# A change to a kernel

A Trainium2 kernel in raw Bass. Each change is traced through the code before it is run; then its result is given, and at the end why.

## The inputs

From the reference program:

~~~python
D_MODEL = 1024
BATCH = 1
SEQ = 256
DEPTH = 2
N_HEADS = 16
HEAD_DIM = D_MODEL // N_HEADS
D_FF = 4 * D_MODEL
N_A_LAYERS = DEPTH // 2
N_B_LAYERS = DEPTH - N_A_LAYERS
MOBA_BLOCK = 256
MOBA_TOPK = 3
MOBA_Q_CHUNK = 16
FOX_Q_BLOCK = 128
RMS_EPS = 1e-6
NEG_INF = -1e30
DEPTH_2 = 1
EXPAND = 2
D_MIX = EXPAND * D_MODEL
D_SSD = D_MIX // 2
D_MLA = D_MIX - D_SSD
SSD_HEAD_DIM = 64
SSD_HEADS = D_SSD // SSD_HEAD_DIM
SSD_GROUPS = 2
SSD_HPG = SSD_HEADS // SSD_GROUPS
SSD_STATE = 128
CONV_WIDTH = 4
CHUNK = 128
MLA_HEADS = 8
QK_NOPE = 64
QK_ROPE = 32
QK_DIM = QK_NOPE + QK_ROPE
V_HEAD = D_MLA // MLA_HEADS
Q_LORA = 384
KV_LORA = 256
ROPE_THETA = 10000.0
Q_BLOCK = 128
D_FF_2 = 2816
N_MOD = 9
EPS = 1e-6
D_CONV = D_SSD + 2 * SSD_GROUPS * SSD_STATE
IN_WIDTHS = (D_SSD, D_SSD, SSD_GROUPS * SSD_STATE, SSD_GROUPS * SSD_STATE,
             SSD_HEADS, Q_LORA, KV_LORA, QK_ROPE)
D_IN_PROJ = sum(IN_WIDTHS)
IN_SPLITS = tuple(int(v) for v in np.cumsum(IN_WIDTHS)[:-1])
def setup_inputs(seed=0):
    out = dict(first_inputs(seed))
    for name, value in second_inputs(seed + 1).items():
        if name != "x":
            out[name + "_2"] = value
    return out
def setup_inputs(seed=0):
    import zlib
    import numpy as np
    out = dict(_drawn_inputs(seed))
    spreads = {}
    factors = {'attn_norm': 8.0,
     'kv_norm': 8.0,
     'mlp_norm': 3.275,
     'final_norm': 2.708,
     'conv_b_2': 7.442,
     'd_skip_2': 7.442,
     'ssd_norm_w_2': 3.302,
     'q_norm_w_2': 8.0,
     'kv_norm_w_2': 3.142,
     'mla_norm_w_2': 3.257,
     'norm_ffn2_2': 3.438}
    for name, (base, spread) in spreads.items():
        noise = np.random.default_rng([zlib.crc32(name.encode()), seed]).standard_normal(out[name].shape)
        drawn = base * np.exp(spread * noise) if base else spread * noise
        out[name] = __import__('jax').numpy.asarray(drawn.astype(out[name].dtype))
    for name, factor in factors.items():
        out[name] = (out[name] * factor).astype(out[name].dtype)
    return out
~~~

## The kernel

This version passes the check below. Parts that the changes do not touch are left out, as marked.

~~~python
from contextlib import ExitStack
import numpy as np
import concourse.bass as bass
from concourse import mybir
ALU = mybir.AluOpType
ACT = mybir.ActivationFunctionType
AX_X = mybir.AxisListType.X
F32 = mybir.dt.float32
F32R = mybir.dt.float32r
I32 = mybir.dt.int32
U32 = mybir.dt.uint32
P = 128
S = 256
TT = S // P
D = 1024
CT = D // P
H = 16
# ... lines 18 to 34 left out
AW = UNIT // CT
RING = 3
U_QK = 0
U_V = U_QK + 2 * D // AW
U_WO0 = U_V + 4
U_MLP0 = U_WO0 + 4
# ... lines 41 to 43 left out
U_Q = U_VS + 4
U_WO1 = U_Q + D // AW
# ... lines 46 to 58 left out
CHUNK0 = {"mlp0": 0, "mlp1": CH1, "ffn1": 2 * CH1, "ffn2": 2 * CH1 + CH2}
MLP_BODY = 3
FFN_BODY = 2
STAGES = ["attn0", "o0", "mlp0", "kv", "q", "o1", "mlp1", "ffn1", "mix", "lat", "mla", "ssd", "ffn2"]
PAIRS = {s: 3 if s == "lat" else 4 for s in STAGES}
PAIR0 = {s: sum(PAIRS[r] for r in STAGES[:i]) for i, s in enumerate(STAGES)}
TR_STAGES = [s for s in STAGES if s not in ("q", "o0", "o1")]
TR0 = {s: sum(PAIRS[r] for r in TR_STAGES[:i]) for i, s in enumerate(TR_STAGES)}
TR0["q"] = TR0["kv"]
NORMS = ["attn0", "mlp0", "kv", "mlp1", "final", "ffn1", "mix", "ffn2", "out"]
TBANK = [4, 6, 5, 7]
ROWS_A = [("attn_norm", 16), ("mlp_norm", 16), ("kv_norm", 8), ("norm_ffn1_2", 8), ("norm_mix_2", 8),
          ("norm_ffn2_2", 8), ("ssd_norm_w_2", 8), ("mla_norm_w_2", 8), ("q_norm_w_2", 3), ("kv_norm_w_2", 2),
          ("c_2", 8), ("conv_b_2", 12)]
ROWS_B = [("b_ada_2", 72), ("conv_w_2", 48)]
COL_A = {n: sum(k for _, k in ROWS_A[:i]) for i, (n, _) in enumerate(ROWS_A)}
# ... lines 75 to 80 stand in the diff
    with ExitStack() as ctx:
        def sb(name, shape, dt=F32):
            return ctx.enter_context(nc.sbuf_tensor(name, shape, dt))
# ... lines 84 to 90 left out
        ah = sb("ah", [P, CT, S], F32R)
        al = sb("al", [P, CT, S], F32R)
        bh = sb("bh", [P, CT, S], F32R)
        bl = sb("bl", [P, CT, S], F32R)
# ... lines 95 to 99 left out
        nB = sb("nB", [P, D])
        ident = sb("ident", [P, P])
        identr = sb("identr", [P, P], F32R)
        maskq = sb("maskq", [P, P], F32R)
        maskt = sb("maskt", [P, P], F32R)
        cum = sb("cum", [P, S])
        dist = sb("dist", [P, SEG])
        vA = sb("vA", [P, NA])
        vB = sb("vB", [P, NB])
        wf = sb("wf", [P, CT, H])
        wfh = sb("wfh", [P, CT, H], F32R)
        wfl = sb("wfl", [P, CT, H], F32R)
        hb = sb("hb", [P, 4, H])
        modT = sb("modT", [P, 3, 24])
        mgain = sb("mgain", [P, 3, CT])
        cact = sb("cact", [P, CT])
# ... lines 116 to 127 left out
        posi = sb("posi", [P, TT], I32)
        ps = ctx.enter_context(nc.psum_tensor("ps", [P, 8, 512], F32))
# ... lines 130 to 135 left out
        st = stage[:]
        qT = st[:, 0:2048].rearrange("p (c n) -> p c n", c=CT)
        kT = st[:, 2048:4096].rearrange("p (c n) -> p c n", c=CT)
        vt = st[:, 4096:6144].rearrange("p (t n) -> p t n", t=TT)
        aslot = st[:, 6144:8192].rearrange("p (b c n) -> p b c n", b=2, c=CT)
        aacc = st[:, 8192:11264].rearrange("p (j n) -> p j n", j=ADA_TILES)
        rows = aacc
        z = st[:, 0:2048].rearrange("p (t n) -> p t n", t=TT)
        xsT = st[:, 2048:4096].rearrange("p (c n) -> p c n", c=CT)
        xdt = st[:, 2048:4096].rearrange("p (t n) -> p t n", t=TT)
        tail = st[:, 4096:4096 + TT * TAILW].rearrange("p (t n) -> p t n", t=TT)
        xs = st[:, 4096:6144].rearrange("p (t n) -> p t n", t=TT)
        vm = st[:, 6144:8192].rearrange("p (t n) -> p t n", t=TT)
        qtok = st[:, 8192:9728].rearrange("p (t n) -> p t n", t=TT)
        ktok = st[:, 9728:11264].rearrange("p (t n) -> p t n", t=TT)
        qTm = st[:, 8192:10240].rearrange("p (h n) -> p h n", h=HM)
# ... lines 152 to 158 stand in the diff
        nac = sm[:, 7, :].rearrange("p (t h) -> p t h", t=TT)
        def conv_buf(u):
            return wflat[:, 512 * (u % 2):512 * (u % 2) + 512].rearrange("p (q n) -> p q n", q=2)
        def conv_w(tap, c):
            j = COL_B["conv_w_2"] + 12 * tap + c
            return vB[:, j:j + 1]
# ... lines 165 to 169 left out
        rows_landed = sem("rows_landed")
        small_landed = sem("small_landed")
        nb_landed = sem("nb_landed")
        const = sem("const")
        rows_T = sem("rows_T")
        vecs = sem("vecs")
# ... lines 176 to 178 left out
        tr_done = sem("tr_done")
# ... lines 180 to 204 left out
        cact_done = sem("cact_done")
# ... lines 206 to 208 left out
        mod_done = sem("mod_done")
        diag_done = sem("diag_done")
        gate_ps = sem("gate_ps")
        gate_done = sem("gate_done")
# ... lines 213 to 261 left out
        def tiles(w):
            return w.rearrange("(c p) n -> p c n", p=P)
# ... lines 264 to 270 left out
        win = tiles(g["w_in_2"][0])
        uq = tiles(g["w_uq_2"][0])
        ukv = tiles(g["w_ukv_2"][0])
        wout = tiles(g["w_out_2"][0])
        ada = tiles(g["w_ada_2"][0])
# ... lines 276 to 279 left out
        def bank(b, n=512):
            return ps[:, b, 0:n]
        def banks(b, n):
            return ps[:].rearrange("p b n -> p (b n)")[:, 512 * b:512 * b + n]
        QK_UNITS = [*range(U_QK, U_V), *range(U_K, U_VS), *range(U_Q, U_WO1)]
        TOK_END = [U_WO0, U_Q, U_Z, U_UQ]
        RES_END = [U_MLP0, U_K, U_MLP1, U_FFN1, U_TAIL, U_FFN2, U_END]
        def up_end(n0, i, j, per, body):
            first = n0 + (1 if per == 2 else 2)
            later = n0 + per * j + (0 if per == 2 else 1)
            return (first if j == 0 else later) if isinstance(i, int) else i * (per * body) + later
        def qk_bank(m):
            return 4 + m % 3 if m < 8 else m % 2
        def unit_size(n):
            if U_TAIL <= n < U_Z:
                return 2 * TAILW
# ... lines 296 to 301 stand in the diff
            for t in range(TT):
                sp.dma_start(x[:, t], g["x"][0, t * P:(t + 1) * P, :]).then_inc(x_landed, 16)
            def load(n, s, src, land=None):
                kn, w = src.shape[1], src.shape[2]
                if not isinstance(n, int) or n >= RING:
                    sp.wait_ge(w_lo, n - RING + 1)
                sp.dma_start(w_view(raw, s, kn, w), src).then_inc(w_landed[s], 16)
            def a_units(n0, w, col0, count):
                for u in range(count):
                    load(n0 + u, slot(n0 + u), w[:, :, col0 + u * AW:col0 + (u + 1) * AW])
            def d_units(n0, w, k0, count, cols):
                for u in range(count):
                    load(n0 + u, slot(n0 + u), w[:, k0 + 2 * u:k0 + 2 * u + 2, cols])
            def mlp(n0, l):
                load(n0, slot(n0), up[l][:, :, 0:AW])
                for i in [0]:
                    for j in range(MLP_BODY):
                        mlp_step(n0, l, i, j)
                with sp.Fori(1, (CH1 - 1) // MLP_BODY) as i:
                    for j in range(MLP_BODY):
                        mlp_step(n0, l, i, j)
                load(n0 + N_MLP - 1, slot(n0 + N_MLP - 1), down[l][:, 2 * CH1 - 2:2 * CH1, :])
            def mlp_step(n0, l, i, j):
                n = n0 + 1 + 2 * j
                load(i * (2 * MLP_BODY) + n, slot(n), up[l][:, :, bass.ds(i * (MLP_BODY * AW) + (j + 1) * AW, AW)])
                load(i * (2 * MLP_BODY) + (n + 1), slot(n + 1), down[l][:, bass.ds(i * (2 * MLP_BODY) + 2 * j, 2), :])
            def swiglu(n0, k):
# ... lines 329 to 333 left out
                with sp.Fori(1, (CH2 - 1) // FFN_BODY) as i:
# ... lines 335 to 337 left out
            def ffn_step(n0, k, i, j):
                gate_w, up_w, down_w = ffn[k]
                n = n0 + 2 + 3 * j
                col = i * (FFN_BODY * AW) + (j + 1) * AW
# ... lines 342 to 348 stand in the diff
            mlp(U_MLP0, 0)
            a_units(U_K, wkv, 0, 4)
            d_units(U_VS, wkv, 0, 4, slice(D, 2 * D))
            a_units(U_Q, foxq, 0, 4)
            d_units(U_WO1, wo[1], 0, 4, slice(0, D))
            mlp(U_MLP1, 1)
# ... lines 355 to 362 left out
            d_units(U_OUT, wout, CT, 4, slice(0, D))
            d_units(U_OUT + 4, wout, 0, 4, slice(0, D))
            swiglu(U_FFN2, 1)
            sp.wait_ge(y_ready, 4)
            sp.dma_start(nB[:], bass.AP(g["norm_final_2"].tensor, 0, [[0, P], [1, D]])).then_inc(nb_landed, 16)
            for t in range(TT):
                sp.wait_ge(out_ready, t + 1)
                sp.dma_start(out[0, t * P:(t + 1) * P, :], x[:, t]).then_inc(stored, 16)
            sp.wait_ge(stored, 16 * TT)
        @block.gpsimd
        def _(pool):
            G = nc.gpsimd
            n = [0]
            def link(ins):
                n[0] += 1
                ins.then_inc(pstep, 1)
                pool.wait_ge(pstep, n[0])
# ... lines 380 to 403 left out
            pool.wait_ge(cact_done, 1)
            for k in range(3):
                if k:
                    pool.wait_ge(a_red, k)
                def fetch(j, b):
                    pool.dma_start(aslot[:, b], ada[:, :, bass.ds(k * 3 * D + j * P, P)]).then_inc(a_landed[b], 16)
                def tile(j, b, r):
                    pool.wait_ge(a_landed[b], 16 * (k * (ADA_TILES // 2) + 1) + r * 16)
                    base = 4 * (k * ADA_TILES + b)
                    v = aslot[:, b]
                    G.tensor_tensor(v, v, cact[:].unsqueeze(2).to_broadcast([P, CT, P]), ALU.mult).then_inc(a_sum, 1)
                    pool.wait_ge(a_sum, base + 1 + r * 8)
                    G.tensor_tensor(v[:, 0:4], v[:, 0:4], v[:, 4:8], ALU.add).then_inc(a_sum, 1)
                    pool.wait_ge(a_sum, base + 2 + r * 8)
                    G.tensor_tensor(v[:, 0:2], v[:, 0:2], v[:, 2:4], ALU.add).then_inc(a_sum, 1)
                    pool.wait_ge(a_sum, base + 3 + r * 8)
                    G.tensor_tensor(aacc[:, bass.ds(j, 1), :], v[:, 0:1], v[:, 1:2], ALU.add).then_inc(a_sum, 1)
# ... lines 421 to 430 left out
        def _(act):
# ... lines 432 to 448 left out
            def splits(upto):
                while done[0] <= upto:
                    split(done[0], slot(done[0]), unit_size(done[0]))
                    done[0] += 1
# ... lines 453 to 459 left out
            def gained(stage_name, dst, gain, shift=None, npairs=4, bank_of=TBANK, ntiles=CT):
                for j in range(npairs):
                    act.wait_ge(tr_done, TR0[stage_name] + j + 1)
                    if stage_name == "q":
                        act.wait_ge(in_ready, PAIR0["kv"] + j + 1)
                    n = min(2, ntiles - 2 * j)
                    for q in range(n):
                        c = 2 * j + q
                        src = ps[:, bank_of[j], q * S:(q + 1) * S]
                        if shift is None:
                            ins = A.activation(dst[:, c], src, ACT.Copy, scale=gain(c))
                        else:
                            ins = A.activation(dst[:, c], src, ACT.Identity, scale=gain(c), bias=shift(c))
                    ins.then_inc(in_hi, 1)
            def scale_rows(idx):
                act.wait_ge(r_ready, idx + 1)
                A.activation(xn[:, 1], x[:, 1], ACT.Copy, scale=newt[:, 2, 1:2]).then_inc(xn1_done, 1)
            def gate_copy(k, factor):
                act.wait_ge(gate_ps, k + 1)
                A.activation(gB[:, 0:512], bank(5), ACT.Copy, scale=factor)
                A.activation(gB[:, 512:D], bank(7), ACT.Copy, scale=factor).then_inc(gate_done, 1)
# ... lines 481 to 497 left out
            def p_copy(hg, h):
# ... lines 499 to 501 left out
                A.activation(pt[:, h % 2], bank(2 + h % 2, SEG), ACT.Copy).then_inc(p_copied, 1)
# ... lines 503 to 517 left out
            def tok_copy(idx, b0, dst):
                act.wait_ge(w_used, TOK_END[idx])
                A.activation(dst, banks(b0, dst.shape[1]), ACT.Copy).then_inc(tok_copied, 1)
            def chunk(cs, used_units, b, silu, buf):
# ... lines 522 to 526 left out
                if silu:
                    A.activation(hr, bank(b), ACT.Silu).then_inc(gated, 1)
                    act.wait_ge(h_sq, cs1)
                    A.activation(hh[:, buf].rearrange("p c n -> p (c n)"), hs, ACT.Copy).then_inc(h_hi, 1)
                else:
                    A.activation(hr, bank(b), ACT.Relu).then_inc(gated, 1)
                    act.wait_ge(gated, cs1)
                    A.activation(hh[:, buf].rearrange("p c n -> p (c n)"), hr, ACT.Square).then_inc(h_hi, 1)
            def mlp(n0, c0):
                def body(i):
                    for j in range(MLP_BODY):
                        chunk(i * MLP_BODY + (c0 + j), up_end(n0, i, j, 2, MLP_BODY), 4 + j, False, j)
                        for q in range(2):
                            n = n0 + 2 * j + 2 + q
                            split(n if isinstance(i, int) else (n, i), slot(n))
                body(0)
                with act.Fori(1, (CH1 - 1) // MLP_BODY) as i:
                    body(i)
                done[0] = n0 + N_MLP
                chunk(c0 + CH1 - 1, n0 + 2 * (CH1 - 1), 4, False, 0)
            def swiglu(n0, c0):
# ... lines 548 to 555 left out
                with act.Fori(1, (CH2 - 1) // FFN_BODY) as i:
                    body(i)
                done[0] = n0 + N_FFN - 1
# ... lines 559 to 584 stand in the diff
                qk_copy(m, qT if m < 4 else kT, m % 4)
# ... lines 586 to 592 stand in the diff
            scale_rows(1)
            gained("mlp0", ah, col(vA, COL_A, "mlp_norm"))
            mlp(U_MLP0, 0)
            splits(U_K + 1)
            square(2)
            scale_rows(2)
            gained("kv", ah, col(vA, COL_A, "kv_norm"))
            gained("q", bh, col(vA, COL_A, "attn_norm", CT))
# ... lines 601 to 609 left out
            A.activation(rowh[0:H], rowf[0:H], ACT.Copy).then_inc(crow_hi, 1)
            splits(U_Q + 1)
            tok_copy(1, 4, vt[:, 0])
# ... lines 613 to 619 stand in the diff
            scale_rows(3)
            gained("mlp1", ah, col(vA, COL_A, "mlp_norm", CT))
            mlp(U_MLP1, CHUNK0["mlp1"])
            splits(U_FFN1 + 1)
            square(4)
# ... lines 625 to 637 stand in the diff
            A.activation(tail[:, 0], banks(0, TAILW), ACT.Copy).then_inc(tail_act, 1)
            act.wait_ge(tail_act, 1)
            act.wait_ge(tail_dve, 1)
# ... lines 641 to 647 left out
            A.activation(aexp[:], hb[:, 2], ACT.Exp).then_inc(al_exp, 1)
# ... lines 649 to 653 left out
            for t in range(TT):
                act.wait_ge(w_used, TOK_END[3])
                ins = A.activation(z[:, t], banks(4 + 2 * t, D), ACT.Silu)
            ins.then_inc(z_done, 1)
            gained("lat", bh, lambda c: (vA[:, COL_A["q_norm_w_2"] + c:COL_A["q_norm_w_2"] + c + 1]),
# ... lines 659 to 662 left out
            for half in range(2):
                act.wait_ge(w_used, U_UKV + 1 + half)
                src = banks(4 * half, 768).rearrange("p (h n) -> p h n", h=4)
                A.activation(ktok[:, 0].rearrange("p (h n) -> p h n", h=HM)[:, 4 * half:4 * half + 4, 0:NOPE],
                             src[:, :, 0:NOPE], ACT.Copy)
                A.activation(vm[:, 0].rearrange("p (h n) -> p h n", h=HM)[:, 4 * half:4 * half + 4],
                             src[:, :, NOPE:192], ACT.Copy).then_inc(mq_tok, 1)
            splits(U_XBC + 1)
            for u in range(6):
# ... lines 672 to 682 left out
                A.activation(dst, conv_buf(u), ACT.Silu).then_inc(conv_out, 1)
# ... lines 684 to 690 left out
            heads(2 * H, HM, lambda b: bank(b, SEG), QK ** -0.5)
# ... lines 692 to 695 left out
            gained("mla", bh, col(vA, COL_A, "mla_norm_w_2"))
# ... lines 697 to 699 left out
            for h in range(H):
# ... lines 701 to 704 left out
                A.activation(tb[:, b, 0:S], bank(b, S), ACT.Exp, bias=nac[:, 0, h:h + 1])
# ... lines 706 to 712 left out
            splits(U_OUT + 3)
            gained("ssd", ah, col(vA, COL_A, "ssd_norm_w_2"))
            splits(U_FFN2 + 1)
# ... lines 716 to 721 stand in the diff
        @block.vector
        def _(dve):
            V = nc.vector
            n = [0]
            done = [0]
            def link(ins):
                n[0] += 1
                ins.then_inc(dstep, 1)
                dve.wait_ge(dstep, n[0])
# ... lines 731 to 737 left out
            def splits(upto):
                while done[0] <= upto:
                    split(done[0], slot(done[0]), unit_size(done[0]))
                    done[0] += 1
            norms = [0]
            def rstd(cols, width, ready=None):
                m, guess, y, p = (newt[:, k, 0:cols] for k in range(4))
                link(V.tensor_scalar(m, sums[:, 0:cols], 1.0 / width, EPS, ALU.mult, ALU.add))
# ... lines 746 to 764 left out
            def gained(stage_name, hi, lo, gain, shift=None, npairs=4, bank_of=TBANK, ntiles=CT):
                for j in range(npairs):
                    dve.wait_ge(in_hi, PAIR0[stage_name] + j + 1)
                    for q in range(min(2, ntiles - 2 * j)):
                        c = 2 * j + q
                        src = ps[:, bank_of[j], q * S:(q + 1) * S]
                        if shift is None:
                            ins = V.scalar_tensor_tensor(lo[:, c], src, gain(c), hi[:, c].bitcast(F32),
                                                         ALU.mult, ALU.subtract)
                        else:
                            if j >= 2 and q == 0:
                                dve.wait_ge(in_ready, PAIR0[stage_name] + j - 1)
                            ins = V.tensor_scalar(tmp2[:, j % 2, q * S:(q + 1) * S], src, gain(c), shift(c),
                                                  ALU.mult, ALU.add)
                    if shift is not None:
                        link(ins)
                        ins = V.tensor_tensor(flat(lo[:, 2 * j:2 * j + 2]), tmp2[:, j % 2],
                                              flat(hi[:, 2 * j:2 * j + 2]).bitcast(F32), ALU.subtract)
                    ins.then_inc(in_ready, 1)
# ... lines 784 to 787 left out
            def tok_copy(idx, b0, dst):
                dve.wait_ge(w_used, TOK_END[idx])
                V.tensor_copy(dst, banks(b0 + 2, dst.shape[1])).then_inc(tok_copied2, 1)
# ... lines 791 to 808 left out
            def block_heads(h0, biased_head, stage_name):
# ... lines 810 to 817 left out
                for h in range(H):
                    dve.wait_ge(scored, h0 + h + 1)
                    if biased_head:
# ... lines 821 to 823 left out
                        V.scalar_tensor_tensor(tb[:, h % 2], dist[:], slope / scale, bank(h % 2, SEG),
                                               ALU.mult, ALU.add).then_inc(biased, 1)
# ... lines 826 to 847 left out
            def residual(idx):
                for t in range(TT):
                    residual_wait(idx, t)
                    V.tensor_tensor(x[:, t], x[:, t], banks(2 * t, D), ALU.add).then_inc(x_ready, 1)
            def gated_residual(idx):
                for t in range(TT):
                    residual_wait(idx, t)
                    link(V.tensor_tensor(xn[:, t], gB[:], banks(2 * t, D), ALU.mult))
                    V.tensor_tensor(x[:, t], x[:, t], xn[:, t], ALU.add).then_inc(x_ready, 1)
            def chunk(cs, b, silu, buf):
# ... lines 858 to 860 left out
                if silu:
                    V.tensor_tensor(hs, hr, bank(b + 1), ALU.mult).then_inc(h_sq, 1)
# ... lines 863 to 867 left out
            def mlp(n0, c0):
                def body(i):
                    for j in range(MLP_BODY):
                        chunk(i * MLP_BODY + (c0 + j), 4 + j, False, j)
                        for q in range(2):
                            u = n0 + 2 * j + 2 + q
                            split(u if isinstance(i, int) else (u, i), slot(u))
                body(0)
                with dve.Fori(1, (CH1 - 1) // MLP_BODY) as i:
                    body(i)
                done[0] = n0 + N_MLP
                chunk(c0 + CH1 - 1, 4, False, 0)
# ... lines 880 to 891 left out
                splits(n0 + N_FFN - 1)
                chunk(c0 + CH2 - 1, 4, True, 0)
# ... lines 894 to 905 stand in the diff
                dve.wait_ge(gate_ps, k + 1)
                V.tensor_scalar(gB[:], banks(b0, D), factor, None, ALU.mult).then_inc(gate_done, 1)
            def log1p(k):
                dve.wait_ge(sp_exp, k)
                V.tensor_scalar(sm[:, 3], sm[:, 2], 1.0, None, ALU.add).then_inc(sp_one, 1)
                dve.wait_ge(sp_one, k)
                link(V.scalar_tensor_tensor(sm[:, 1], sm[:, 3], -1.0, sm[:, 2], ALU.add, ALU.subtract))
# ... lines 913 to 921 left out
            def gcol(name, off=0):
                return lambda c: vA[:, COL_A[name] + off + c:COL_A[name] + off + c + 1]
            norm(0)
            dve.wait_ge(rows_T, 1)
# ... lines 926 to 931 stand in the diff
            V.tensor_tensor(wfl[:], wf[:], wfh[:].bitcast(F32), ALU.subtract).then_inc(wf_done, 1)
            for m in range(8):
# ... lines 934 to 952 stand in the diff
            dve.wait_ge(f_ps, 1)
            V.tensor_copy(rowf[0:H], ps[0:H, 3, 0:S]).then_inc(f_copied, 1)
            dve.wait_ge(f_done, 1)
            link(V.tensor_tensor(by_t(sm[:, 0]), by_t(bank(3, TT * H)), hb[:, 0:1].to_broadcast([P, TT, H]), ALU.add))
# ... lines 957 to 960 left out
            dve.wait_ge(crow_ps, 1)
            V.tensor_scalar(rowf[0:H], ps[0:H, 3, 0:S], -(DH ** 0.5), None, ALU.mult).then_inc(row_f, 1)
# ... lines 963 to 974 stand in the diff
            splits(U_FFN1 + 1)
            residual(3)
            dve.wait_ge(sq_done, 2 * 4 + 2)
            dve.wait_ge(nb_landed, 16)
            r = rstd(2, D)
# ... lines 980 to 985 stand in the diff
            swiglu(U_FFN1, CHUNK0["ffn1"])
            splits(U_TAIL + 1)
# ... lines 988 to 993 stand in the diff
            for j in range(16):
                ins = V.memset(trig[:, 3, j:j + 1], float(np.float32(10000.0 ** (-2.0 * j / ROPE))))
            link(ins)
            link(V.tensor_copy(newt[:, 4, 0:TT], posi[:]))
# ... lines 998 to 1002 left out
            link(V.tensor_scalar(turns[:, 0], ang[:, 0], float(1 / two_pi), rnd, ALU.mult, ALU.add))
            link(V.tensor_scalar(turns[:, 1], ang[:, 1], float(1 / two_pi), 0.25, ALU.mult, ALU.add))
            link(V.tensor_scalar(turns[:, 1], turns[:, 1], rnd, None, ALU.add))
            link(V.tensor_scalar(trig[:, 1], trig[:, 1], -rnd, None, ALU.add))
            c1 = 6.28125
            c2 = float(np.float32(two_pi - c1))
            link(V.scalar_tensor_tensor(trig[:, 2], trig[:, 1], -c1, trig[:, 0], ALU.mult, ALU.add))
            link(V.tensor_scalar(red[:, 1], red[:, 1], float(np.pi / 2), None, ALU.add))
            link(V.scalar_tensor_tensor(trig[:, 2], trig[:, 1], -c2, trig[:, 2], ALU.mult, ALU.add))
# ... lines 1012 to 1017 left out
            link(V.tensor_tensor(by_t(sm[:, 0]), tail[:, :, DT0:DT0 + H], hb[:, 1:2].to_broadcast([P, TT, H]), ALU.add))
# ... lines 1019 to 1030 left out
            V.scalar_tensor_tensor(by_t(sm[:, 6]), by_t(sm[:, 5]), -1.0,
                                   aexp[:].unsqueeze(1).to_broadcast([P, TT, H]), ALU.mult, ALU.mult).then_inc(ssd_in, 1)
# ... lines 1033 to 1049 left out
            for half in range(2):
                dve.wait_ge(w_used, U_UKV + 1 + half)
                src = banks(4 * half + 2, 768).rearrange("p (h n) -> p h n", h=4)
                V.tensor_copy(kt4[:, 1, 4 * half:4 * half + 4, 0:NOPE], src[:, :, 0:NOPE])
                V.tensor_copy(vm[:, 1].rearrange("p (h n) -> p h n", h=HM)[:, 4 * half:4 * half + 4],
                              src[:, :, NOPE:192]).then_inc(mq_tok2, 1)
# ... lines 1056 to 1108 left out
            V.tensor_scalar(sm[:, 7], bank(2, TT * H), -1.0, None, ALU.mult).then_inc(ac_done, 1)
# ... lines 1110 to 1113 left out
            for h in range(H):
# ... lines 1115 to 1117 left out
                V.tensor_tensor(pb[:, h % 2], tb[:, h % 2], cb[:, h // CT], ALU.mult).then_inc(dec_m, 1)
# ... lines 1119 to 1138 left out
            dve.wait_ge(gate_done, 3)
            gated_residual(6)
            dve.wait_ge(sq_done, 2 * 8 + 2)
            dve.wait_ge(nb_landed, 32)
            r = rstd(2, D)
            for t in range(TT):
                V.scalar_tensor_tensor(x[:, t], x[:, t], r[:, t:t + 1], nB[:], ALU.mult, ALU.mult).then_inc(out_ready, 1)
        @block.tensor
        def _(pe):
# ... lines 1148 to 1209 left out
            def norm_T(j, before=None):
                n = (j if j < 4 else j - 1) + 1
                transposes(xn, [(xn_done, n), (xn1_done, n)], before=before)
# ... lines 1213 to 1263 left out
            def pair_score(h, rows):
                c, r = h // 2, slice(64 * (h % 2), 64 * (h % 2) + 64)
                o = bank(h % 2, SEG)
                ins = T.matmul(o[:, 0:P], qT[r, c, 0:P], kT[r, c, 0:P], start=True, stop=not rows)
                if rows:
                    mask_and_row(o, 0, h)
                ins = T.matmul(o[:, P:SEG], qT[r, c, P:S], kT[r, c, :], start=True, stop=not rows)
                return mask_and_row(o, 1, h) if rows else ins
            def mask_and_row(o, t, h):
                lo, hi = (0, P) if t == 0 else (P, SEG)
                sel = identr[:, h:h + 1].to_broadcast([P, P])
                T.matmul(o[:, hi - P:hi], identr[:], maskq[:], start=False, stop=False)
                T.matmul(o[:, lo:hi], sel, rowh[:, 0:hi - lo], start=False, stop=False)
                return T.matmul(o[:, lo:hi], sel, rowl[:, 0:hi - lo], start=False, stop=True)
            def mla_score(h):
                o = bank(h % 2, SEG)
                k = kTm[h // 4][0:QK, h % 4]
                T.matmul(o[:, 0:P], qTm[0:QK, h, 0:P], k[:, 0:P], start=True, stop=False)
                T.matmul(o[:, 0:P], identr[:], maskq[:], start=False, stop=True)
                T.matmul(o[:, P:SEG], qTm[0:QK, h, P:S], k, start=True, stop=False)
                return T.matmul(o[:, S:SEG], identr[:], maskq[:], start=False, stop=True)
# ... lines 1285 to 1297 stand in the diff
                    d_unit(n0 + u, slot(n0 + u), 0, 2, D, ah, al, 2 * u, u == 0, False, stage_name)
                pe.wait_ge(in_ready, PAIR0[stage_name] + 4)
                last_d_unit(n0 + 3, slot(n0 + 3), ah, al, 6)
            def mlp(n0, c0, stage_name):
                def up_(n, s, cs, b, name=None):
                    if not isinstance(cs, int) or cs - c0 >= MLP_BODY:
                        pe.wait_ge(gated, cs - (MLP_BODY - 1))
                    a_unit(n, s, b, ah, al, name)
                def body(i):
                    st_ = isinstance(i, int)
                    for j in range(MLP_BODY):
                        u = n0 + 1 + 2 * j
                        up_(u if st_ else (u, i), slot(u), i * MLP_BODY + (c0 + j + 1), 4 + (j + 1) % MLP_BODY)
                        pe.wait_ge(h_ready, i * MLP_BODY + (c0 + j + 1))
                        d_unit(u + 1 if st_ else (u + 1, i), slot(u + 1), 0, 2, D, hh[:, j], hl[:, j], 0,
                               st_ and j == 0, False)
                up_(n0, slot(n0), c0, 4, stage_name)
                body(0)
                with pe.Fori(1, (CH1 - 1) // MLP_BODY) as i:
                    body(i)
                pe.wait_ge(h_ready, c0 + CH1)
                last_d_unit(n0 + N_MLP - 1, slot(n0 + N_MLP - 1), hh[:, 0], hl[:, 0], 0)
# ... lines 1320 to 1340 left out
            pe.wait_ge(rows_landed, 16 * (len(ROWS_A) + len(ROWS_B)))
            T.transpose(ps[:, 0, 0:NA], rows[0:NA, 0, :], ident[0:NA, 0:NA])
            T.transpose(ps[:, 0, P:P + NB], rows[0:NB, 1, :], ident[0:NB, 0:NB]).then_inc(rows_T, 1)
            norm_T(0)
            for m in range(8):
                if m >= 3:
                    pe.wait_ge(qk_copied, m - 2)
                a_unit(U_QK + m, slot(U_QK + m), qk_bank(m), ah, al, "attn0" if m == 0 else None)
            d_units(U_V, 4, 0, ah, al)
            pe.wait_ge(qk_copied, 8)
            pe.wait_ge(tok_copied, 1)
# ... lines 1352 to 1362 stand in the diff
                    pe.wait_ge(in_ready, PAIR0["kv"] + c // 2 + 1)
                o = ps[0:H, 3, 0:S]
                T.matmul(o, wfh[:, c], ah[:, c], start=(c == 0), stop=False)
                T.matmul(o, wfh[:, c], al[:, c], start=False, stop=False)
                ins = T.matmul(o, wfl[:, c], ah[:, c], start=False, stop=(c == CT - 1))
            ins.then_inc(f_ps, 1)
            for m in range(8, 12):
                pe.wait_ge(qk_copied, m - 1)
                a_unit(U_K + m - 8, slot(U_K + m - 8), qk_bank(m), ah, al)
                if m == 8:
                    pe.wait_ge(f_copied, 1)
                    for t in range(TT):
                        ins = T.transpose(ps[:, 3, t * H:(t + 1) * H], rowf[0:H, t * P:(t + 1) * P], ident[0:H, 0:H])
# ... lines 1376 to 1378 left out
            T.matmul(ps[0:H, 3, 0:S], lf[:, 0], cum[:], start=True, stop=False)
            T.matmul(ps[0:H, 3, P:S], lf[:, 1], cum[:, 0:P], start=False, stop=True).then_inc(crow_ps, 1)
            pe.wait_ge(in_ready, PAIR0["q"] + 4)
            d_units(U_VS, 4, 4, ah, al)
# ... lines 1383 to 1386 left out
            pe.wait_ge(tok_copied, 2)
            pe.wait_ge(tok_copied2, 2)
# ... lines 1389 to 1401 stand in the diff
            pe.wait_ge(tail_dve, 1)
            transposes(xn, [(lat_done, 1)] * TT, [0, 1, 2], 5)
# ... lines 1404 to 1413 left out
            for u in range(6):
                if u >= 3:
                    pe.wait_ge(conv_acc, u - 2)
                a_unit(U_XBC + u, slot(U_XBC + u), u % 3, ah, al)
# ... lines 1418 to 1420 left out
            for t in range(TT):
                for c in range(CT):
                    ins = T.transpose(ps[:, 4 + 2 * t + c // 4, (c % 4) * P:(c % 4 + 1) * P],
                                      xsT[:, c, t * P:(t + 1) * P], ident[:])
# ... lines 1425 to 1451 left out
            T.matmul(ps[0:H, 3, P:S], a[:, 1], cum[:, 0:P], start=False, stop=True).then_inc(cb_ps, 1)
# ... lines 1453 to 1456 left out
            def decay_rows(h):
# ... lines 1458 to 1463 left out
                T.matmul(o[:, 0:P], identr[:], maskt[:], start=False, stop=True)
                T.matmul(o[:, S:SEG], sel, rowh[:, P:S], start=True, stop=False)
                T.matmul(o[:, S:SEG], sel, rowl[:, P:S], start=False, stop=False)
                T.matmul(o[:, S:SEG], identr[:], maskt[:], start=False, stop=True).then_inc(row_ps, 1)
# ... lines 1468 to 1479 left out
            pe.wait_ge(gate_done, 2)
# ... lines 1481 to 1484 left out
            for u in range(4, 7):
                d_unit(U_OUT + u, slot(U_OUT + u), 0, 2, D, ah, al, 2 * u - 8, False, False, "ssd")
# ... lines 1487 to 1493 stand in the diff
        "ffn1_w_up_2", "ffn1_w_down_2", "norm_mix_2", "w_in_2", "conv_w_2", "conv_b_2", "dt_bias_2", "a_log_2",
        "d_skip_2", "ssd_norm_w_2", "q_norm_w_2", "w_uq_2", "kv_norm_w_2", "w_ukv_2", "mla_norm_w_2", "w_out_2",
        "norm_ffn2_2", "ffn2_w_gate_2", "ffn2_w_up_2", "ffn2_w_down_2", "norm_final_2"]
_OUTS = [((1, S, D), "float32")]
def kernel(**inputs):
# ... lines 1499 to 1504 left out
    for name in _INS:
        a = _np.ascontiguousarray(inputs[name])
        arrays[f"in_{name}_dram"] = a
        args[name] = nc.dram_tensor(f"in_{name}_dram", a.shape, _mybir.dt.from_np(a.dtype), kind="ExternalInput").ap()
    shape, dtype = _OUTS[0]
    out = nc.dram_tensor("out_0_dram", shape, _mybir.dt.from_np(_np.dtype(dtype)), kind="ExternalOutput").ap()
# ... lines 1511 to 1513 left out
~~~

## The check

Each version is built for the chip and then run in the instruction-level simulator with its race detector on. The run must end, and the outputs must be finite and agree with the reference within bounds. A version can fail by a data race, a semaphore race, a deadlock, NaN or inf, wrong values, a read of memory that it has not written, or a refusal by the build. The simulator fills memory that was never written with NaN and refuses most reads of bytes that still belong to an earlier tile.

## Change 1, to the kernel above

~~~diff
--- before.py
+++ after.py
@@ -75,6 +75,8 @@
 COL_B = {n: sum(k for _, k in ROWS_B[:i]) for i, (n, _) in enumerate(ROWS_B)}
 NA = sum(k for _, k in ROWS_A)
 NB = sum(k for _, k in ROWS_B)
+WAIT_FOR_NORM = 28
+WAIT_FOR_GAIN = 6
 ADA_TILES = 24
 def build(nc, t_in, out):
     g = t_in
@@ -152,7 +154,7 @@
         kTm = [st[:, 10240:11264].rearrange("p (h n) -> p h n", h=4), gB[:].rearrange("p (h n) -> p h n", h=4)]
         cb = st[:, 8192:8192 + 2 * SEG].rearrange("p (g n) -> p g n", g=2)
         sq_scratch = st[:, 9216:11264].rearrange("p (t n) -> p t n", t=TT)
-        diag = st[:, 9216:10240].rearrange("p (c n) -> p c n", c=CT)
+        diag_of = [st[:, a:a + 1024].rearrange("p (c n) -> p c n", c=CT) for a in (0, 9216, 9216)]
         bc = nB[:].rearrange("p (c n) -> p c n", c=4)
         tmp2 = wflat[:, 1024:2048].rearrange("p (b n) -> p b n", b=2)
         rope = wflat[:, 1024:2048].rearrange("p (k n) -> p k n", k=4)
@@ -296,6 +298,15 @@
             if U_UQ <= n < U_XBC:
                 return 768 if n == U_UQ + 1 else 2 * 768
             return UNIT
+        def load_rows(queue, first, last):
+            both = [(n, k, COL_A[n], 0) for n, k in ROWS_A] + [(n, k, COL_B[n], 1) for n, k in ROWS_B]
+            for name, k, row0, tbl in both[first:last]:
+                v = g[name]
+                src = {1: lambda: v.rearrange("(r n) -> r n", n=P),
+                       2: lambda: v.rearrange("l (r n) -> (l r) n", n=P),
+                       3: lambda: v.rearrange("l j (r n) -> (l j r) n", n=P)}[len(v.shape)]()
+                queue.dma_start(rows[row0:row0 + k, tbl, :], src).then_inc(rows_landed, 16)
+        ON_ACT = 7
         block = ctx.enter_context(nc.Block())
         @block.sync
         def _(sp):
@@ -342,7 +353,15 @@
                 load(i * (3 * FFN_BODY) + (n), slot(n), gate_w[:, :, bass.ds(col, AW)])
                 load(i * (3 * FFN_BODY) + (n + 1), slot(n + 1), up_w[:, :, bass.ds(col, AW)])
                 load(i * (3 * FFN_BODY) + (n + 2), slot(n + 2), down_w[:, bass.ds(i * (2 * FFN_BODY) + 2 * j, 2), :])
+            load_rows(sp, ON_ACT, len(ROWS_A) + len(ROWS_B))
             a_units(U_QK, qkv, 0, 3)
+            for j, name in enumerate(("b_f", "dt_bias_2", "a_log_2", "d_skip_2")):
+                sp.dma_start(hb[:, j, :], bass.AP(g[name].tensor, 0, [[0, P], [1, H]])).then_inc(small_landed, 16)
+            sp.dma_start(wf[:], tiles(g["w_f"])).then_inc(small_landed, 16)
+            for t in range(TT):
+                sp.dma_start(posi[:, t:t + 1],
+                             g["positions_2"][0:1, t * P:(t + 1) * P].rearrange("a p -> p a")).then_inc(small_landed, 16)
+            sp.dma_start(nB[:], bass.AP(g["final_norm"].tensor, 0, [[0, P], [1, D]])).then_inc(nb_landed, 16)
             a_units(U_QK + 3, qkv, 3 * AW, 5)
             d_units(U_V, qkv, 0, 4, slice(2 * D, 3 * D))
             d_units(U_WO0, wo[0], 0, 4, slice(0, D))
@@ -559,26 +578,15 @@
                 splits(n0 + N_FFN - 1)
                 chunk(c0 + CH2 - 1, n0 + 3 * (CH2 - 1) + 1, 4, True, 0)
             col = lambda tab, cols, name, off=0: (lambda c: tab[:, cols[name] + off + c:cols[name] + off + c + 1])
-            for tbl, (names, row0) in enumerate(((ROWS_A, COL_A), (ROWS_B, COL_B))):
-                for name, k in names:
-                    v = g[name]
-                    src = {1: lambda: v.rearrange("(r n) -> r n", n=P),
-                           2: lambda: v.rearrange("l (r n) -> (l r) n", n=P),
-                           3: lambda: v.rearrange("l j (r n) -> (l j r) n", n=P)}[len(v.shape)]()
-                    act.dma_start(rows[row0[name]:row0[name] + k, tbl, :], src).then_inc(rows_landed, 16)
-            for j, name in enumerate(("b_f", "dt_bias_2", "a_log_2", "d_skip_2")):
-                act.dma_start(hb[:, j, :], bass.AP(g[name].tensor, 0, [[0, P], [1, H]])).then_inc(small_landed, 16)
-            act.dma_start(wf[:], tiles(g["w_f"])).then_inc(small_landed, 16)
-            for t in range(TT):
-                act.dma_start(posi[:, t:t + 1],
-                             g["positions_2"][0:1, t * P:(t + 1) * P].rearrange("a p -> p a")).then_inc(small_landed, 16)
-            act.dma_start(nB[:], bass.AP(g["final_norm"].tensor, 0, [[0, P], [1, D]])).then_inc(nb_landed, 16)
+            load_rows(act, 0, ON_ACT)
             square(0)
+            scale_rows(0)
+            splits(0)
+            act.wait_ge(vecs, 1)
+            gained("attn0", ah, col(vA, COL_A, "attn_norm"))
+            splits(1)
+            A.activation(cact[:], vA[:, COL_A["c_2"]:COL_A["c_2"] + CT], ACT.Silu).then_inc(cact_done, 1)
             splits(2)
-            act.wait_ge(vecs, 1)
-            A.activation(cact[:], vA[:, COL_A["c_2"]:COL_A["c_2"] + CT], ACT.Silu).then_inc(cact_done, 1)
-            scale_rows(0)
-            gained("attn0", ah, col(vA, COL_A, "attn_norm"))
             act.wait_ge(small_landed, 16 * (5 + TT))
             A.activation(wfh[:], wf[:], ACT.Copy).then_inc(wf_hi, 1)
             for m in range(8):
@@ -586,7 +594,6 @@
                 splits(m + 3)
             splits(U_WO0 + 1)
             tok_copy(0, 0, vt[:, 0])
-            splits(U_WO0 + 2)
             block_heads(0, lambda b: tb[:, b])
             splits(U_MLP0 + 1)
             square(1)
@@ -613,7 +620,7 @@
             for m in range(4):
                 splits(U_Q + m + 2)
                 qk_copy(12 + m, qT, m)
-            splits(U_WO1 + 2)
+            splits(U_WO1 + 1)
             block_heads(H, lambda b: bank(b, SEG))
             splits(U_MLP1 + 1)
             square(3)
@@ -625,13 +632,14 @@
             gate_copy(0, 0.5)
             square(5)
             scale_rows(4)
-            act.wait_ge(mod_done, 3)
+            act.wait_ge(mod_done, 1)
             mod = lambda k: (lambda c: mgain[:, k, c:c + 1], lambda c: modT[:, k, c:c + 1])
             gained("ffn1", ah, *mod(0))
             swiglu(U_FFN1, CHUNK0["ffn1"])
             splits(U_TAIL + 1)
             square(6)
             scale_rows(5)
+            act.wait_ge(mod_done, 2)
             gained("mix", ah, *mod(1))
             splits(U_TAIL + 5)
             act.wait_ge(w_used, TOK_END[2])
@@ -716,6 +724,7 @@
             square(7)
             gate_copy(2, 0.5)
             scale_rows(6)
+            act.wait_ge(mod_done, 3)
             gained("ffn2", ah, *mod(2))
             swiglu(U_FFN2, CHUNK0["ffn2"])
             square(8)
@@ -894,12 +903,12 @@
             def modulation(k, normw):
                 dve.wait_ge(a_red, k + 1)
                 b0 = COL_B["b_ada_2"] + ADA_TILES * k
-                link(V.tensor_tensor(modT[:, k], bank(7, ADA_TILES), vB[:, b0:b0 + ADA_TILES], ALU.add))
+                link(V.tensor_tensor(modT[:, k], bank(6, ADA_TILES), vB[:, b0:b0 + ADA_TILES], ALU.add))
                 w0 = COL_A[normw]
                 V.scalar_tensor_tensor(mgain[:, k], modT[:, k, CT:2 * CT], 1.0, vA[:, w0:w0 + CT],
                                        ALU.add, ALU.mult).then_inc(mod_done, 1)
             def gate_diag(k):
-                V.tensor_tensor(diag, ident[:].unsqueeze(1).to_broadcast([P, CT, P]),
+                V.tensor_tensor(diag_of[k], ident[:].unsqueeze(1).to_broadcast([P, CT, P]),
                                 modT[:, k, 2 * CT:3 * CT].unsqueeze(2).to_broadcast([P, CT, P]),
                                 ALU.mult).then_inc(diag_done, 1)
             def gate_copy(k, b0, factor):
@@ -926,6 +935,7 @@
             V.tensor_copy(vA[:], bank(0, NA))
             V.tensor_copy(vB[:], ps[:, 0, P:P + NB]).then_inc(vecs, 1)
             dve.wait_ge(vecs, 1)
+            splits(0)
             gained("attn0", ah, al, gcol("attn_norm"))
             splits(2)
             dve.wait_ge(wf_hi, 1)
@@ -934,19 +944,17 @@
                 splits(m + 3)
             splits(U_WO0 + 1)
             tok_copy(0, 0, vt[:, 1])
-            splits(U_WO0 + 2)
             dve.wait_ge(const, 1)
             block_heads(0, True, "o0")
             splits(U_MLP0 + 1)
             residual(0)
             norm(1)
-            modulation(0, "norm_ffn1_2")
             gained("mlp0", ah, al, gcol("mlp_norm"))
             mlp(U_MLP0, 0)
             splits(U_K + 1)
             residual(1)
             norm(2)
-            modulation(1, "norm_mix_2")
+            modulation(0, "norm_ffn1_2")
             gained("kv", ah, al, gcol("kv_norm"))
             gained("q", bh, bl, gcol("attn_norm", CT))
             splits(U_K + 2)
@@ -963,12 +971,11 @@
             rows_lo(1)
             splits(U_Q + 1)
             tok_copy(1, 4, vt[:, 1])
-            splits(U_WO1 + 2)
+            splits(U_WO1 + 1)
             block_heads(H, False, "o1")
             splits(U_MLP1 + 1)
             residual(2)
             norm(3)
-            modulation(2, "norm_ffn2_2")
             gained("mlp1", ah, al, gcol("mlp_norm", CT))
             mlp(U_MLP1, CHUNK0["mlp1"])
             gate_diag(0)
@@ -980,6 +987,7 @@
             for t in range(TT):
                 V.scalar_tensor_tensor(x[:, t], x[:, t], r[:, t:t + 1], nB[:], ALU.mult, ALU.mult).then_inc(x_ready, 1)
             norm(5)
+            modulation(1, "norm_mix_2")
             def mod(k):
                 return lambda c: mgain[:, k, c:c + 1], lambda c: modT[:, k, c:c + 1]
             gained("ffn1", ah, al, *mod(0))
@@ -988,6 +996,7 @@
             dve.wait_ge(gate_done, 1)
             gated_residual(4)
             norm(6)
+            modulation(2, "norm_ffn2_2")
             gained("mix", ah, al, *mod(1))
             ang, turns, red = (trig[:, k].rearrange("p (k t j) -> p k t j", k=2, t=TT) for k in range(3))
             dve.wait_ge(small_landed, 16 * (5 + TT))
@@ -1285,13 +1294,17 @@
             def ada_sum(k):
                 pe.wait_ge(a_sum, 4 * ADA_TILES * (k + 1))
                 for j in range(ADA_TILES):
-                    ins = T.matmul(ps[:, 7, j:j + 1], aacc[:, j, :], cum[:, P:P + 1], start=True, stop=True)
+                    ins = T.matmul(ps[:, 6, j:j + 1], aacc[:, j, :], cum[:, P:P + 1], start=True, stop=True)
                 ins.then_inc(a_red, 1)
+            def keep_clock(count, b=4):
+                for _ in range(count):
+                    T.matmul(bank(b).rearrange("p (c n) -> p c n", n=P), identr[:],
+                             identr[:].unsqueeze(1).to_broadcast([P, 4, P]), start=True, stop=True)
             def gate_rows(k, b):
                 pe.wait_ge(diag_done, k + 1)
                 for q in range(2):
                     ins = T.matmul(bank(b[q]), cum[:, P:S],
-                                   diag[:, 4 * q:4 * q + 4].rearrange("p c n -> p (c n)"), start=True, stop=True)
+                                   diag_of[k][:, 4 * q:4 * q + 4].rearrange("p c n -> p (c n)"), start=True, stop=True)
                 ins.then_inc(gate_ps, 1)
             def wo_units(n0, stage_name):
                 for u in range(3):
@@ -1352,11 +1365,12 @@
             pe.wait_ge(tok_copied2, 1)
             block_heads(0, lambda h: pair_score(h, False), biased)
             wo_units(U_WO0, "o0")
+            keep_clock(WAIT_FOR_NORM)
+            norm_T(1)
+            keep_clock(WAIT_FOR_GAIN, 0)
+            mlp(U_MLP0, 0, "mlp0")
             ada_sum(0)
-            norm_T(1, {6: (mod_done, 1)})
-            mlp(U_MLP0, 0, "mlp0")
-            ada_sum(1)
-            norm_T(2, {6: (mod_done, 2)})
+            norm_T(2, {2: (mod_done, 1)})
             pe.wait_ge(wf_done, 1)
             for c in range(CT):
                 if c % 2 == 0:
@@ -1389,13 +1403,18 @@
             pe.wait_ge(crow_done, 1)
             block_heads(H, lambda h: pair_score(h, True), exped)
             wo_units(U_WO1, "o1")
-            ada_sum(2)
-            norm_T(3, {6: (mod_done, 3)})
+            keep_clock(WAIT_FOR_NORM)
+            norm_T(3)
+            keep_clock(WAIT_FOR_GAIN, 0)
             mlp(U_MLP1, CHUNK0["mlp1"], "mlp1")
             gate_rows(0, (5, 7))
-            norm_T(5, {4: (gate_done, 1)})
+            ada_sum(1)
+            norm_T(5, {2: (mod_done, 2), 4: (gate_done, 1)})
+            keep_clock(WAIT_FOR_GAIN, 0)
             swiglu(U_FFN1, CHUNK0["ffn1"], "ffn1")
-            norm_T(6)
+            ada_sum(2)
+            norm_T(6, {2: (mod_done, 3)})
+            keep_clock(WAIT_FOR_GAIN, 0)
             d_units(U_TAIL, 4, 0, ah, al, "mix", width=TAILW)
             d_units(U_Z, 4, 4, ah, al)
             pe.wait_ge(tail_act, 1)
@@ -1487,7 +1506,9 @@
             pe.wait_ge(in_ready, PAIR0["ssd"] + 4)
             last_d_unit(U_OUT + 7, slot(U_OUT + 7), ah, al, 6)
             gate_rows(2, (5, 7))
+            keep_clock(WAIT_FOR_NORM - 8)
             norm_T(7, {4: (gate_done, 3)})
+            keep_clock(WAIT_FOR_GAIN, 0)
             swiglu(U_FFN2, CHUNK0["ffn2"], "ffn2")
 _INS = ["x", "attn_norm", "moba_w_qkv", "fox_w_q", "w_o", "kv_norm", "w_kv", "w_f", "b_f", "mlp_norm", "w_up",
         "w_down", "final_norm", "c_2", "positions_2", "w_ada_2", "b_ada_2", "norm_ffn1_2", "ffn1_w_gate_2",
~~~

### Trace

1. Hunks, in order.
 - Constants WAIT_FOR_NORM=28, WAIT_FOR_GAIN=6.
 - `diag` becomes `diag_of`: st 0:1024 for k=0, st 9216:10240 for k=1 and 2.
 - `load_rows` and ON_ACT=7: rows DMAs divided between the SP and ACT queues; `rows_landed`.
 - SP takes hb, wf, posi and nB loads; `small_landed`, `nb_landed`.
 - ACT start reordered: scale_rows(0), splits(0), gained, splits(1), cact, splits(2).
 - `splits(U_WO0 + 2)` removed and `splits(U_WO1 + 2)` lowered to +1, on ACT and DVE.
 - ACT `mod_done` waits become 1, 2, 3, before ffn1, mix, ffn2.
 - ada_sum and modulation move from bank 7 to bank 6 and to later places; the norm_T keys change from 6 to 2.
 - DVE gains splits(0) before gained attn0.
 - PE gains `keep_clock` in bank 4 or bank 0.

2. Rows. ROWS_A has 12 entries and ROWS_B 2, so `both` has 14. ACT issues 0..6, SP 7..13, each +16: 224. PE waits `16 * (len(ROWS_A) + len(ROWS_B))` = 224, the full total, so mixing two queues in one semaphore cannot release it early. Row offsets come from COL_A/COL_B, tables 0 and 1, as before. `small_landed` gets 4+1+2=7 increments, and the waits are for 16*(5+2)=112. `nb_landed` reaches 16 on the first nB load and 32 on the later one, both from SP.

3. Can SP block before those loads? The first `a_units(U_QK, qkv, 0, 3)` covers n=0,1,2, below RING=3, so no `w_lo` wait; small loads follow, then unit 3 waits `w_lo` 1. DVE produces that in splits(0), after `norm(0)` and `rows_T`. Its row loads are ahead of it on SP. No cycle.

4. ACT start. scale_rows(0) waits `r_ready` 1, which comes from DVE `norm(0)`, fed by square(0). splits(0) needs unit 0 landed. `vecs` comes from DVE after `rows_T`, before DVE's own splits(0). gained on ACT waits `tr_done`; PE issues norm_T(0) after rows_T and needs xn, whose half 1 ACT has just written. DVE splits(0) needs ACT's hi half of unit 0, issued before ACT's gained. DVE splits(2) comes after its gained, and ACT reaches splits(1) and splits(2) after its own. The orders agree. cact reads vA after the `vecs` wait, which still precedes it. Pool writes aacc over `rows` only after `cact_done`, hence after PE's row transposes.

5. Removed splits. Does PE starve on U_WO0+2? wo_units follows block_heads, and ACT and DVE run `splits(U_MLP0 + 1)` after theirs, which covers U_WO0+2 upward because `done` is a running counter. Unit U_MLP0+1 reuses the slot of U_WO0+2, freed by PE in wo_units, which needs the splits of U_WO0+2 and in_ready from the o0 stage. The U_WO1 case is identical; `splits(U_Q + m + 2)` at m=3 already reaches U_WO1+1. It ends without a cycle.

6. ada_sum(0) in bank 6 after mlp0. Last user of bank 6 there: with MLP_BODY=3 the hidden bank is 4+j, and j=2 gives bank 6. Before that body's d_unit PE waits `h_ready`, `i * MLP_BODY + (c0 + j + 1)`, which follows ACT's Relu read. The final chunk uses bank 4. After swiglu the pairs are evidently 4/5 and 6/7; parts of that loop are left out, but each d_unit needs the gated product made from those banks. Bank 6 is free in all three places.

7. Next writer of bank 6: TBANK=[4,6,5,7], pair 1, column tile c=2. The new key 2 waits on mod_done 1, 2, 3, raised after modulation has read bank 6. The old pairing, key 6 with bank 7, and the kept pairing, key 4 with bank 5 of `gate_rows(0, (5, 7))`, fit this indexing. While DVE reads bank 6, PE can be writing bank 4 only. The Trainium skill's PSUM page makes same-bank, same-quadrant access by two engines an error; different banks are clean.

8. Deadlock at norm 2: PE runs ada_sum(0), waits a_sum 96, raises a_red 1, then transposes c=0,1. DVE runs norm(2), modulation(0) waiting a_red 1, raises mod_done 1. Pool's k=0 needs only cact and landings; k=1 waits a_red 1 and ends at a_sum 192 for ada_sum(1); k=2 waits a_red 2 and ends at 288. All PE sums precede their norm_T. Closed.

9. Modulation freshness. ACT waits mod_done 1 before mod(0), 2 before mod(1), 3 before mod(2). DVE reads mgain in gained after `in_hi`, raised by ACT after that wait, so its own earlier write is ordered too. modT is linked before gate_diag(0) reads it.

10. Stage storage. aacc (8192:11264) and aslot (6144:8192) now live until ada_sum(2). gate_diag(0) would have hit aacc at 9216 while Pool makes k=1; that is the reason for st 0:1024. That range is qT, last read by PE's second attention, complete before residual(2) on DVE. z is written there by ACT after the U_Z units, which PE issues after gate_rows(0). tail ends at 4096+2*TAILW, with TAILW about 688, below 6144. vm, qtok and ktok come after ada_sum(2). diag_of[1] at 9216 belongs to the later output gate.

11. Does sq_scratch (9216:11264) clash? Its users are in left-out lines; it overlaps `aacc`, which lives until ada_sum(2), so square cannot use it for every index, and its start above cb (ends 8960) suggests the ssd phase. This stays the least visible spot.

12. keep_clock(28) in bank 4 after wo_units: last_d_unit waits in_ready PAIR0+4, so the o0/o1 reads of the TBANK banks are over. Before norm_T(7) the same holds for ssd through `PAIR0["ssd"] + 4`, and gate_rows(2) occupies only 5 and 7.

13. keep_clock(6, 0) overwrites bank 0, which held the residual sums. It follows norm_T, which waits xn_done and xn1_done; these come after rstd, which needs the squares of both x rows, hence residual's reads of banks 0..3. It holds at norms 1, 3, 5, 6, 7. The following d_units start bank 0 afresh with start on their first unit, so the identity sums are cleared.

14. Operands: identr stationary [128,128], moving [128,4,128] with step 0, output 512 fp32, one bank. Both inputs are float32r, as in `T.matmul(o, identr[:], maskq[:] ...)`. identr's writer is left out; PE reaches keep_clock only after heads gated by DVE's `const` wait, and the same const sequence makes dist.

15. Weighing: the riskiest new access is keep_clock's write of bank 0 and the longer life of aacc. The first closes through xn_done behind residual, the second through st 0:1024 for k=0 and the a_red waits. No fault follows from the printed lines; the remaining doubt is the unseen use of sq_scratch and of const. The forecast is a pass.

Verdict before the run: it passes the check (chance of passing: 79 in 100).

### Result

The version passed the check.

## Why change 1 passed

A near version failed with a data race:

~~~text
RaceCondition: Single-core race (core 0)
WRITE(ah) without proper synchronization with prior op READ(ah) which is PE instruction #756, but this WRITE is only synchronized with PE instructions through #744.
Prior Instruction I-4777 :  PE Matmult out=[dt.float32@ps_set:[[4096, 128], [1, 512]]] in=[dt.float32r@ah_set:[[2048, 128], [1, 512]], dt.float32r@identr_set:[[128, 128], [1, 128]]] start_tensor_calc=True stop_tensor_calc=True tile_size=(128, 128) tile_position=(0, 0) 
[cut]
~~~

From that version to this one:

~~~diff
--- before.py
+++ after.py
@@ -1299,5 +1299,6 @@
             def keep_clock(count, b=4):
                 for _ in range(count):
-                    T.matmul(bank(b), identr[:], ah[:, 0:2].rearrange("p c n -> p (c n)"), start=True, stop=True)
+                    T.matmul(bank(b).rearrange("p (c n) -> p c n", n=P), identr[:],
+                             identr[:].unsqueeze(1).to_broadcast([P, 4, P]), start=True, stop=True)
             def gate_rows(k, b):
                 pe.wait_ge(diag_done, k + 1)
~~~

The riskiest new line is the operand of `keep_clock`. PE issues `keep_clock(WAIT_FOR_GAIN, 0)` after `norm_T`, while ACT's `gained` waits only on `act.wait_ge(tr_done, TR0[stage_name] + j + 1)` and then writes `ah`. That semaphore comes from the transposes and cannot cover matmuls issued after them. The passing version reads only `identr` in both operands, a constant that no printed line writes again, so ACT's writes touch nothing `keep_clock` reads.

The near version read `ah[:, 0:2]`, tiles 0 and 1, exactly what pair 0 of `gained` writes. Its message names a PE Matmult with moving `ah` and stationary `identr`, #756, while the write is ordered only through PE #744. The writer and call are not named; likely ACT's `gained` against a `WAIT_FOR_GAIN` call. The `WAIT_FOR_NORM` calls stand before the transposes, and the Trainium skill's TensorE page says matmuls complete in program order, so `tr_done` covers them.

The rule, that a write needs a wait covering the last earlier read by another engine, comes from the message and the code. The output side holds too: bank 0's residual sums are read before `xn` is ready, and later groups start it afresh.

The trace in hindsight. The forecast was right. Steps 12 and 13 closed the written banks, step 10 the storage, and steps 6 to 8 the move to bank 6; these recount correctly (688 columns of tail ending at 5472, semaphore totals 224, 112, 96, 192 and 288). The missing point is in step 14: it checks that `identr` is legal and earlier written, but never asks whether a `keep_clock` input is written while PE reads it, which is where the near version failed. Steps 3, 4, 6, 7, 11 and 14 rest partly on left-out lines: `split`, `swiglu`, `transposes`, the square scratch and the writer of `identr`. The pass settles their doubts, `sq_scratch` and `const` included, for the simulator only; a chip run is not run.

To carry over. When filler matmuls are added after the instruction that signals a consumer, check their inputs as well as their output bank: whatever that consumer then writes must not be read by them, since its wait covers only earlier instructions.
